# A change to a kernel

A Trainium2 kernel in raw Bass. Each change is traced through the code before it is run; then its result is given, and at the end why.

## The inputs

From the reference program:

~~~python
D_MODEL = 1024
BATCH = 1
SEQ = 256
DEPTH = 1
CTX_LEN = 256
GRID_W = 64
D_CONV = 1024
CONV_W = 3
N_Q_HEADS = 8
N_KV_HEADS = 2
HEAD_DIM = 128
GROUP = N_Q_HEADS // N_KV_HEADS
ROPE_THETA = 10000.0
D_FF = 2816
Q_BLOCK = 128
EPS = 1e-6
N_MOD = 9
Q_W = N_Q_HEADS * HEAD_DIM
KV_W = N_KV_HEADS * HEAD_DIM
PIECE_WIDTHS = (D_CONV, D_CONV, D_CONV, Q_W, KV_W, KV_W, 2 * D_MODEL)
D_IN = int(sum(PIECE_WIDTHS))
SPLITS = tuple(int(s) for s in np.cumsum(PIECE_WIDTHS)[:-1])
N_HEADS = 8
HEAD_DIM_2 = 64
N_KV = 2
GROUP_2 = N_HEADS // N_KV
ROT_DIM = HEAD_DIM_2 // 4
ROPE_THETA_2 = 500000.0
CMP_BLOCK = 32
CMP_STRIDE = 16
CMP_HIDDEN = 4 * HEAD_DIM_2
SEL_BLOCK = 64
SEL_TOPK = 16
WINDOW = 512
N_NSA_BRANCHES = 3
ATTN_WIDTH = N_HEADS * HEAD_DIM_2
KV_WIDTH = N_KV * HEAD_DIM_2
POOL_WIDTH = 512
POOL_WINDOWS = (2, 4, 8, 16)
POOL_GROUP = POOL_WIDTH // len(POOL_WINDOWS)
D_FF_2 = 4 * D_MODEL
IN_WIDTH = sum(IN_SIZES)
NEG_INF = -1e30
FORCE_SCORE = 1e4
def setup_inputs(seed=0):
    out = dict(first_inputs(seed))
    for name, value in second_inputs(seed + 1).items():
        if name != "x":
            out[name + "_2"] = value
    return out
def setup_inputs(seed=0):
    import zlib
    import numpy as np
    out = dict(_drawn_inputs(seed))
    spreads = {}
    factors = {'ctx': 5.715,
     'norm1_g': 3.085,
     'norm3_g': 3.623,
     'q_norm_g': 8.0,
     'k_norm_g': 8.0,
     'cmp_pe_k_2': 64.0,
     'cmp_pe_v_2': 8.0}
    for name, (base, spread) in spreads.items():
        noise = np.random.default_rng([zlib.crc32(name.encode()), seed]).standard_normal(out[name].shape)
        drawn = base * np.exp(spread * noise) if base else spread * noise
        out[name] = __import__('jax').numpy.asarray(drawn.astype(out[name].dtype))
    for name, factor in factors.items():
        out[name] = (out[name] * factor).astype(out[name].dtype)
    return out
~~~

## The kernel

This version passes the check below. Parts that the changes do not touch are left out, as marked.

~~~python
import itertools
from contextlib import ExitStack
import concourse.bass as bass
from concourse import mybir
F32 = mybir.dt.float32
F32R = mybir.dt.float32r
ACT = mybir.ActivationFunctionType
ALU = mybir.AluOpType
AX_X = mybir.AxisListType.X
ds = bass.ds
P = 128
D = 1024
KD = D // P
S = 256
CTX = 256
NB = S + CTX
TT = S // P
EPS = 1e-6
SUMMED = KD - 2
D_FF = 2816
SLABS = (8, 8, 6)
HQ, HKV, HD = 8, 2, 128
# ... lines 23 to 31 left out
MOD_QUARTERS = 4
MOD_FRONT = 2 * MOD_QUARTERS
# ... lines 34 to 38 left out
H2, G2, R2H, DH = 8, 2, 4, 64
C2_KC = H2 * DH
C2_KS = C2_KC + 2 * G2 * DH
C2_KW = C2_KS + 2 * G2 * DH
C2_GATE = C2_KC + 6 * G2 * DH
C2_POOL = C2_GATE + 3 * H2
C2_MERGE = C2_POOL + 512
CB, CS = 32, 16
NC = (S - CB) // CS + 1
NCP = 16
CH = 4 * DH
# ... lines 50 to 57 left out
K_CMUL = K_CADD + TT * NC
K_CNT = K_CMUL + TT * NC
K_SUM = K_CNT + len(POOLS) * PAD
K_END = K_SUM + 32
V_C, V_N1, V_N2, V_N3, V_F1, V_MIX, V_MLP, V_F2 = 0, *(KD * i for i in range(2, 9))
V_CONV = 9 * KD
V_PS = V_CONV + 3 * KD
V_QG = V_PS + 4
# ... lines 66 to 70 left out
L_POOL = KD * 3 * H2
L_W2 = L_POOL + len(POOLS) * P
L_END = L_W2 + 2 * 2 * DH
STAGES = (("ffn1", 34), ("k", 1), ("v", 1), ("q", 4), ("gates", 8), ("conv", 8), ("bg", 4), ("merge", 8),
          ("wout", 4), ("ffn2", 34), ("kcvc", 1), ("ksvs", 1), ("kwvw", 1), ("q2", 2), ("pool", 2),
          ("gates2", 8), ("merge2", 4), ("wout2", 4), ("ff", 32))
FIRST = {}
_n = 0
for _name, _units in STAGES:
    FIRST[_name] = _n
    _n += _units
UNITS = _n
# ... lines 83 to 88 stand in the diff
            return ctx.enter_context(nc.sbuf_tensor(name, shape, dt))
        def sem(name):
            return ctx.enter_context(nc.semaphore(name))
        raw = sb("raw", [P, 2, SLOT])
        w_hi = sb("w_hi", [P, 2, SLOT], F32R)
        w_lo = sb("w_lo", [P, 2, SLOT], F32R)
        wide_scr = sb("wide_scr", [P, 2, SLOT])
        x = sb("x", [P, KD, NB])
        x_hi = sb("x_hi", [P, KD, NB], F32R)
        x_lo = sb("x_lo", [P, KD, NB], F32R)
        h_hi = sb("h_hi", [P, KD, NB], F32R)
        h_lo = sb("h_lo", [P, KD, NB], F32R)
# ... lines 101 to 105 left out
        ones = sb("ones", [P, P])
# ... lines 107 to 118 left out
        q_scale = sb("q_scale", [P, HQ * TT])
# ... lines 120 to 129 left out
        wg_hi = sb("wg_hi", [P, KD, 3 * H2], F32R)
        wg_lo = sb("wg_lo", [P, KD, 3 * H2], F32R)
        g_tok = sb("g_tok", [P, TT, 3 * H2])
        hid = sb("hid", [P, 2, 2, G2 * NCP])
        kc_r = sb("kc_r", [P, 2, NC])
        vc_tok = sb("vc_tok", [P, G2, DH])
        pc = sb("pc", [P, TT, P])
        sc_c = sb("sc_c", [P, TT, NC])
        tick = sb("tick", [P, 1])
        table = sb("table", [P, 1])
        ps_u = ctx.enter_context(nc.psum_tensor("ps_u", [P, 4, 512], F32))
        ps_a = ctx.enter_context(nc.psum_tensor("ps_a", [P, 4, 512], F32))
# ... lines 142 to 145 left out
        w_pool = late_w[:, L_POOL:L_W2].rearrange("p (i n) -> p i n", i=4)
# ... lines 147 to 151 left out
        q_sq = scr[:, 4 * NB:8 * NB].rearrange("p (h n) -> p h n", h=HQ)
# ... lines 153 to 159 left out
        mixed = scr[:, 0:2 * NB].rearrange("p (i n) -> p i n", i=4)
        pooled = x[:, 4:8, S:NB]
# ... lines 162 to 166 left out
        cmp_k = scr[:, 7 * NB:8 * NB].rearrange("p (l g c) -> p l g c", l=CS, g=G2)
        cmp_v = s1[:, 0, :].rearrange("p (l g c) -> p l g c", l=CS, g=G2)
        cmp_in = (cmp_k, cmp_v)
        g_feat = s1[0:3 * H2, 1, 0:S]
        hid_parts = q_cur
# ... lines 172 to 180 stand in the diff
        swap1 = cst[:, K_R1:K_R1 + P]
        swap2 = cst[:, K_R2:K_R2 + P]
        cos1, sin1, cos2, sin2 = (cst[:, k:k + S] for k in (K_C1, K_S1, K_C2, K_S2))
        cadd = cst[:, K_CADD:K_CADD + TT * NC].rearrange("p (t c) -> p t c", t=TT)
        cmul = cst[:, K_CMUL:K_CMUL + TT * NC].rearrange("p (t c) -> p t c", t=TT)
        eps = cst[:, K_EPS:K_EPS + 1]
        def vcol(v, m):
            return vec[:, v + m:v + m + 1] if isinstance(m, int) else vec[:, ds(m + v, 1)]
# ... lines 189 to 191 left out
        x_landed = [sem("tokens_landed0"), sem("tokens_landed1")]
# ... lines 193 to 206 left out
        ones_ready = sem("ones_ready")
# ... lines 208 to 210 left out
        sq_sums = sem("squares_summed")
# ... lines 212 to 250 left out
        qk_done = sem("qk_done")
        top_done = sem("top_done")
        nb_ready = sem("neg_top_ready")
        exp_done = sem("exp_done")
# ... lines 255 to 285 left out
        rope2_done = sem("rope2_done")
        k2_zeroed = sem("k2_lo_zeroed")
# ... lines 288 to 293 left out
        pool_copied = sem("pool_copied")
# ... lines 295 to 297 left out
        mixed_done = sem("pool_mixed")
        ph_done = sem("pool_hi_done")
# ... lines 300 to 311 left out
        def _(sp):
            def load(pr, k, kcs):
                sp.wait_ge(l_ready, 4 * pr + (2 * k + 2))
                cols = slice(0, kcs * 2 * P)
                sp.dma_start(raw[:, k % 2, cols], a["stream"][2 * pr + k, :, cols]).then_inc(raw_landed[k % 2], LANDED)
            def units(first, count, kcs=KD):
                with sp.Fori(0, count // 2) as p:
                    for j in range(2):
                        load(p, first + j, kcs)
                if count % 2:
                    load(0, first + count - 1, kcs)
            def run(first, end):
# ... lines 324 to 334 stand in the diff
                if n < 4:
                    sp.wait_ge(mod_done, MOD_FRONT + n - 3)
                elif n < MOD_SUMMED + 4:
                    sp.wait_ge(mod_added, 4 * (n - 3))
                else:
                    sp.wait_ge(mod_done, MOD_FRONT + n - MOD_SUMMED - 3)
                mod_load(MOD_FRONT + n, n % 4)
            for n in range(MOD_RIDE):
                load(0, 2 + n, KD)
# ... lines 344 to 350 left out
            def cmp_weights(i):
                for c in range(2):
                    ins = sp.dma_start(cmp_w[i][:, c, :], a["cmp_w"][2 * i + c])
                    ins.then_inc(cmp_landed[i], 16)
            run(FIRST["ffn2"], FIRST["ffn2"] + 4)
            sp.wait_ge(drained, FIRST["wout"] + 2)
# ... lines 357 to 360 left out
            sp.wait_ge(xl_ready, 4 * KD)
            cmp_weights(1)
            run(FIRST["kcvc"] + 4, UNITS)
            for i in range(4):
                chunks = slice(2 * i, 2 * i + 2)
                sp.wait_ge(x_normed, 2 * i + 2)
                sp.dma_start(out[:, chunks, :], x[:, chunks, 0:S]).then_inc(stored, 16)
            sp.wait_ge(stored, 16 * 4)
        @block.gpsimd
        def _(pool):
            def sums(n, width):
                for kc in range(1, SUMMED):
                    pool.wait_ge(sq_ready, KD * n + kc + 1)
                    if kc > 1:
                        pool.wait_ge(sq_sums, (SUMMED - 1) * n + kc - 1)
                    pool.tensor_tensor(sq[:, 0, 0:width], sq[:, 0, 0:width], sq[:, kc, 0:width], ALU.add).then_inc(sq_sums, 1)
# ... lines 377 to 388 left out
            def pool_group(i):
                w = POOLS[i]
                first = 7 * i
                pool.wait_ge(pool_copied, i // 2 + 1)
                if i:
                    pool.wait_ge(pooled_ready, i)
                pool.tensor_copy(p_pad[:, PAD:PAD + S], pooled[:, i, :]).then_inc(pool_steps, 1)
                pool.wait_ge(pool_steps, first + 1)
                width, step = 1, 0
                bufs = (s1[:, 0, :], s1[:, 1, :])
                while width < w:
# ... lines 400 to 404 left out
                    pool.wait_ge(pool_steps, first + 1 + step)
                    width *= 2
                sums_w, res = bufs[(step - 1) % 2], bufs[step % 2]
                cnt = cst[:, K_CNT + i * PAD:K_CNT + (i + 1) * PAD]
                pool.tensor_tensor(res[:, 0:PAD], sums_w[:, PAD:2 * PAD], cnt, ALU.mult)
                pool.tensor_scalar(res[:, PAD:S], sums_w[:, 2 * PAD:PAD + S], 1.0 / w, None, ALU.mult)\
# ... lines 411 to 417 stand in the diff
                pool_group(r)
            sums(4, S)
            sums(5, S)
        @block.scalar
# ... lines 422 to 429 stand in the diff
                act.wait_ge(halves_done, 4 * pr + (2 * k + half + 1))
                cols = slice(half * HALF, (half + 1) * HALF)
                act.activation(w_hi[:, k % 2, cols], raw[:, k % 2, cols], ACT.Copy).then_inc(h_ready, 1)
            def splits(pr, k):
                split(pr, k, 0)
                split(pr, k, 1)
            def done(pr, k):
                act.wait_ge(halves_done, 4 * pr + (2 * k + 6))
            def bank(k, t, n=S):
                return ps_u[:, 2 * (k % 2) + t, 0:n]
# ... lines 440 to 443 left out
            def token_squares(half):
                for kc in range(4 * half, 4 * half + 4):
                    act.wait_ge(x_landed[half], 16)
# ... lines 447 to 449 left out
            def roots(n, tiles, width=D):
                act.wait_ge(stat_done, n + 1)
                act.activation(root[:, 0:tiles], ps_a[:, 3, 0:tiles], ACT.Sqrt, bias=eps, scale=1.0 / width)\
                   .then_inc(root_done, 1)
            def norm_hi(i, n, shift):
                for kc in range(KD):
                    act.wait_ge(z_ready, 8 * i + kc + 1)
                    for s, cols in segs(n):
                        if shift is None:
                            ins = act.activation(x_hi[:, kc, cols], sq[:, kc, cols], ACT.Copy)
                        else:
                            ins = act.activation(x_hi[:, kc, cols], sq[:, kc, cols], ACT.Identity,
                                                 bias=mods[:, shift * KD + kc, s:s + 1])
                    ins.then_inc(xh_ready, 1)
            def squares(pr, k, m, n, gain=None):
                act.wait_ge(drained, 2 * pr + (k + 3))
                for t in range(2):
                    if gain is not None:
                        act.activation(sq[:, m + t, S:NB], x[:, m + t, 0:S], ACT.Square, scale=vcol(gain, m + t))
                    act.activation(sq[:, m + t, 0:n], x[:, m + t, 0:n], ACT.Square).then_inc(sq_ready, 1)
            def out_step(pr, k0, i, n, gain=None, last=True, more=True):
# ... lines 471 to 490 left out
            def swiglu(base, count, n, gain):
                def slab(pr, k, c, chunks, last):
                    with act.Fori(0, chunks // 2) as p:
                        for j in range(2):
# ... lines 495 to 498 left out
                            act.activation(h_hi[:, 2 * p + j, 0:n], t1[:, j, 0:n], ACT.Copy).then_inc(hh_done, 1)
# ... lines 500 to 508 left out
            act.activation(wg_hi[:], wg, ACT.Copy).then_inc(wg_done, 1)
# ... lines 510 to 521 left out
            act.activation(root[:, 0:8], ps_a[:, 1, 8:16], ACT.Sqrt, bias=eps, scale=1.0 / HD).then_inc(kroot_done, 1)
# ... lines 523 to 540 left out
            act.activation(root[:, 16:32], ps_a[:, 1, 16:32], ACT.Sqrt, bias=eps, scale=1.0 / HD).then_inc(qroot_done, 1)
# ... lines 542 to 547 left out
            def head1_hi(h):
                act.wait_ge(pv_done, h + 1)
                act.activation(h_hi[:, h, S:NB], ps_a[:, 2, 0:S], ACT.Copy).then_inc(oh_ready, 1)
            def head1(pr, i, first=False):
# ... lines 552 to 554 left out
                for qt in range(TT):
                    act.wait_ge(nb_ready, 2 * h + (qt + 1))
                    act.activation(probs[:, qt, :], ps_a[:, qt, :], ACT.Exp, bias=neg_top[:, qt:qt + 1],
                                   scale=q_scale[:, ds(2 * h + qt, 1)], accum_out=total[:, qt:qt + 1]).then_inc(exp_done, 1)
                split(pr, k + 2, 0)
                done(pr, k)
                act.activation(s1[:, i % 2, 0:S], bank(k, 0), ACT.Copy).then_inc(cg_copied, 1)
# ... lines 562 to 571 left out
            with act.Fori(0, 2) as p:
                for j in range(2):
                    k = FIRST["bg"] + j
                    split(p, k + 2, 0)
                    for t in range(2):
                        act.wait_ge(y_done, 4 * p + (2 * j + t + 1))
                        act.activation(h_hi[:, 4 * p + (2 * j + t), 0:S], t1[:, t, 0:S], ACT.Copy).then_inc(yh_done, 1)
                    split(p, k + 2, 1)
            head1_hi(HQ - 1)
            with act.Fori(0, 4) as p:
                for j in range(2):
# ... lines 583 to 585 left out
                    act.activation(x_hi[:, 2 * p + j, 0:S], t1[:, j, 0:S], ACT.Copy).then_inc(zh_done, 1)
# ... lines 587 to 594 left out
            splits(0, FIRST["kcvc"] + 1)
# ... lines 596 to 599 left out
            def queries(g):
                done(0, k + 3 + g)
                for t in range(2):
                    for b in range(2):
                        ins = act.activation(q2[g * DH:(g + 1) * DH, 2 * t + b, :],
                                             ps_u[b * DH:(b + 1) * DH, 2 * ((k + 3 + g) % 2) + t, 0:S],
                                             ACT.Copy, scale=float(DH) ** -0.5)
                ins.then_inc(kv2_copied, 1)
            def hidden_parts(i):
                act.wait_ge(hid_done, i + 1)
                act.activation(hid_parts[:, i, :], ps_a[:, 0, i * CH:(i + 1) * CH], ACT.Copy).then_inc(parts_copied, 1)
            def gelu():
                act.wait_ge(hid_turned, 1)
                act.activation(hid[:], ps_a[:, 0, 0:4 * G2 * NCP].rearrange("p (i h c) -> p i h c", i=2, h=2), ACT.Gelu_apprx_tanh)\
                   .then_inc(gelu_done, 1)
            splits(0, k + 2)
            act.wait_ge(gt_done, 1)
            act.activation(g_feat, ps_a[0:3 * H2, 1, 0:S], ACT.Sigmoid).then_inc(gt_sig, 1)
            splits(0, k + 3)
            act.wait_ge(gt_turned, 1)
            act.activation(g_tok[:], ps_a[:, 1, 0:TT * 3 * H2].rearrange("p (t c) -> p t c", t=TT), ACT.Copy).then_inc(gt_ready, 1)
            hidden_parts(0)
            splits(0, k + 4)
            hidden_parts(1)
            def keys_hi():
                act.wait_ge(rope2_done, 2)
                for g in range(G2):
                    for half in range(2):
                        act.activation(k2_st[half * DH:(half + 1) * DH, 0, g, :, :],
# ... lines 629 to 641 stand in the diff
            for g in range(G2):
                split(0, k + 5 + g, 0)
                queries(g)
# ... lines 645 to 656 stand in the diff
                   .then_inc(pta_ready, 1)
            def exps(h):
                act.wait_ge(masked, 3 * h + 3)
                for qt, rows in ((0, probs_lo), (1, probs_hi)):
                    for b in range(2):
# ... lines 662 to 666 left out
                ins.then_inc(exp_done, 1)
            def gates_out(r, g):
                kg = FIRST["gates2"] + g
                done(r, kg)
                act.activation(gates2[:, 2 * r + g, :, :], ps_u[:, 2 * (kg % 2):2 * (kg % 2) + 2, 0:S], ACT.Copy)\
                   .then_inc(g2_copied, 1)
            def head_hi(h, r, g):
                act.wait_ge(pv_done, HQ + h + 1)
                act.activation(h_hi[g * DH:(g + 1) * DH, r, 0:S], ps_a[g * DH:(g + 1) * DH, 2, 0:S], ACT.Copy)\
                   .then_inc(oh_ready, 1)
            def head(h, r, g, before, first=False):
                kg = FIRST["gates2"] + g
                if not first:
                    turned_probs(h - 1)
                exps(h)
                split(r, kg + 2, 0)
                if not first:
                    head_hi(h - 1, *before)
# ... lines 685 to 692 stand in the diff
            head(5, 2, 1, (2, 0))
            head(6, 3, 0, (2, 1))
            head(7, 3, 1, (3, 0))
# ... lines 696 to 702 stand in the diff
            def gate_sigmoids(u):
                act.activation(gates2[:, 2 * u:2 * u + 2, :, :], gates2[:, 2 * u:2 * u + 2, :, :], ACT.Sigmoid).then_inc(g2_done, 1)
            gate_sigmoids(0)
            for u in range(4):
                k = FIRST["merge2"] + u
# ... lines 708 to 712 left out
                act.activation(x_hi[:, 2 * u:2 * u + 2, 0:S], t1[:, 0, :].rearrange("p (m n) -> p m n", m=2), ACT.Copy)\
                   .then_inc(zh_done, 1)
            for i in range(4):
# ... lines 716 to 720 left out
                for t in range(2):
                    act.activation(x_hi[:, m + t, S:NB], x[:, m + t, 0:S], ACT.Identity, scale=vcol(V_MLP, m + t)).then_inc(xh_ready, 1)
# ... lines 723 to 726 left out
            def relu2(pr, k, c, last):
                with act.Fori(0, 2) as p:
                    for j in range(2):
# ... lines 730 to 733 left out
                        for t in range(2):
                            act.wait_ge(prod_done, c + 4 * p + (2 * j + t + 1))
                            act.activation(h_hi[:, 4 * p + (2 * j + t), 0:S], t1[:, t, 0:S], ACT.Copy).then_inc(hh_done, 1)
                        split(pr + p, k + j + 2, 1)
                for i in range(4):
                    out_step(pr, k + 4, i, S, None, last, not (last and i >= 2))
# ... lines 740 to 744 left out
        def _(dve):
            dve.memset(ones[:], 1.0).then_inc(ones_ready, 1)
# ... lines 747 to 749 left out
            dve.memset(one_col[:], 0.0).then_inc(ones_ready, 1)
            dve.memset(pc[:], 0.0).then_inc(ones_ready, 1)
            dve.memset(tick[:], 0.0).then_inc(o1_done, 1)
            dve.memset(vc_tok[:], 0.0).then_inc(ones_ready, 1)
            dve.wait_ge(ones_ready, 4)
            for v in range(2):
                dve.memset(one_col[:, v, v:v + 1], 1.0).then_inc(ones_ready, 1)
            def split(pr, k, half):
                if half == 0:
                    dve.wait_ge(drained, 2 * pr + k)
                cols = slice(half * HALF, (half + 1) * HALF)
                dve.wait_ge(h_ready, 4 * pr + (2 * k + half + 1))
                dve.tensor_tensor(w_lo[:, k % 2, cols], raw[:, k % 2, cols], w_hi[:, k % 2, cols].bitcast(F32),
                                  ALU.subtract).then_inc(l_ready, 1)
            def splits(pr, k):
                split(pr, k, 0)
                split(pr, k, 1)
            def done(pr, k):
                dve.wait_ge(halves_done, 4 * pr + (2 * k + 6))
# ... lines 769 to 807 left out
            def spread(n, tiles):
                dve.wait_ge(root_done, n + 1)
                dve.reciprocal(rstd[:, 0:tiles], root[:, 0:tiles]).then_inc(recip_done, 1)
                dve.wait_ge(recip_done, n + 1)
                for t in range(tiles):
                    ins = dve.tensor_scalar(t1[:, 0, t * P:(t + 1) * P], ident, rstd[:, t:t + 1], None, ALU.mult)
                ins.then_inc(diag_done, 1)
            def norm_lo(n, i, width, scale, shift, at=0, between=None):
# ... lines 816 to 822 left out
                def lo(kc):
                    dve.wait_ge(xh_ready, 8 * i + kc + 1)
                    for s, cols in segs(width):
                        hi = x_hi[:, kc, cols].bitcast(F32)
                        if shift is None:
                            ins = dve.tensor_tensor(x_lo[:, kc, cols], sq[:, kc, cols], hi, ALU.subtract)
                        else:
                            ins = dve.scalar_tensor_tensor(x_lo[:, kc, cols], sq[:, kc, cols],
# ... lines 831 to 841 left out
            def modulated(i, scale):
                return lambda kc, s: am[:, i, kc, s:s + 1]
            def plain(v):
                return lambda kc, s: vcol(v, kc)
            def add_out(pr, k, m, n, gate, b=None):
                done(pr, k)
# ... lines 848 to 856 left out
            def out_step(pr, k0, i, n, gate, last=True, more=True):
                hurry = last and more and i >= 2
# ... lines 859 to 862 left out
                    split(pr, k0 + i + 1, 1)
                if more and not hurry:
                    split(pr, k0 + i + 2, 1)
            dve.wait_ge(vec_ready, 1)
            spread(0, 4)
# ... lines 868 to 875 stand in the diff
            def swiglu(base, count, n, i):
                def gate(m, s):
                    return gate_half[:, i, m, s:s + 1]
                def pair(pr, k, c, m, j):
                    split(pr, k + 2, 0)
# ... lines 881 to 883 left out
                    dve.tensor_tensor(h_lo[:, m, 0:n], t1[:, j, 0:n], h_hi[:, m, 0:n].bitcast(F32), ALU.subtract).then_inc(drained, 1)
# ... lines 885 to 889 left out
                def outs(pr, k, last):
                    for o in range(4):
                        out_step(pr, k, o, n, gate, last)
# ... lines 893 to 1004 left out
            def head1(pr, i, first=False):
                k, h = FIRST["conv"] + i, 2 * pr + i
                dve.wait_ge(qk_done, h + 1)
# ... lines 1008 to 1016 left out
                dve.wait_ge(exp_done, 2 * h + 2)
# ... lines 1018 to 1025 left out
                dve.tensor_scalar(t1[:, 0, 0:S], u_pad[:, 0:S], vcol(V_CONV, h), None, ALU.mult).then_inc(conv_terms, 1)
# ... lines 1027 to 1087 left out
            spread(3, 4)
# ... lines 1089 to 1092 left out
            done(0, k)
            for t in range(2):
                dve.memset(cmp_in[t][:, :, :, NC:NCP], 0.0)
                for g in range(G2):
                    for j in range(2):
                        rows = slice(j * DH, (j + 1) * DH)
                        src = ps_u[g * DH:(g + 1) * DH, 2 * (k % 2) + t, j * CS:j * CS + NC * CS]
                        pos = pec[rows, t * CB + j * CS:t * CB + (j + 1) * CS]
                        ins = dve.tensor_tensor(cmp_in[t][rows, :, g, 0:NC], src.rearrange("p (c l) -> p l c", l=CS),
                                                pos.unsqueeze(2).broadcast_to([DH, CS, NC]), ALU.add)
                ins.then_inc(cmp_ready if t == 0 else drained, 1)
            split(0, k + 2, 1)
            for kc in range(KD):
                ins = dve.scalar_tensor_tensor(x[:, kc, 0:S], x[:, kc, 0:S], vcol(V_F1, kc), ps_a[:, 2, 0:S], ALU.mult, ALU.mult)
            ins.then_inc(x_scaled, 1)
            for b in range(2):
                split(0, k + 3 + b, 0)
                done(0, k + 1 + b)
# ... lines 1111 to 1113 left out
            def rope2(n, rows, bank_cols, cos, sin, dst=None):
                dve.wait_ge(rope2_swapped, n + 1)
                if n:
                    dve.wait_ge(rope2_done, n)
                width = rows.shape[-1]
                dve.tensor_tensor(t1[:, 0, 0:width], rows, cos, ALU.mult)
                dve.tensor_tensor(t1[:, 1, 0:width], bank_cols, sin, ALU.mult).then_inc(rope2_terms, 1)
                dve.wait_ge(rope2_terms, n + 1)
                dve.tensor_tensor(rows if dst is None else dst, t1[:, 0, 0:width], t1[:, 1, 0:width], ALU.add)\
                   .then_inc(rope2_done, 1)
            def queries(g):
                split(0, k + 5 + g, 0)
                dve.wait_ge(kv2_copied, g + 1)
                dve.drain().then_inc(drained, 1)
                split(0, k + 5 + g, 1)
            def keys_lo():
                dve.wait_ge(k2_hi, 2 * G2)
                for g in range(G2):
                    rows = slice(g * DH, (g + 1) * DH)
                    dve.tensor_tensor(k2_st[rows, 1, g, :, :], kk2[rows, :].rearrange("p (b n) -> p b n", b=2),
                                      k2_st[rows, 0, g, :, :].bitcast(F32), ALU.subtract).then_inc(k2_stacked, 1)
            def cmp_keys_lo():
                dve.wait_ge(k2_hi, 4 * G2)
                for g in range(G2):
                    rows = slice(g * DH, (g + 1) * DH)
                    dve.tensor_tensor(kc_st[rows, 1, g, 0:NC], kc_r[rows, 1, :], kc_st[rows, 0, g, 0:NC].bitcast(F32), ALU.subtract)\
                       .then_inc(k2_stacked, 1)
            def queries_lo(r):
                dve.wait_ge(q2_hi, G2 * (r + 1))
                for g in range(G2):
                    rows, others = slice(g * DH, (g + 1) * DH), slice((1 - g) * DH, (2 - g) * DH)
                    dve.tensor_tensor(q2_st[others, 2 * r + g, :], q2[rows, r, :], q2_st[rows, 2 * r + g, :].bitcast(F32), ALU.subtract)\
# ... lines 1146 to 1182 stand in the diff
            def maxima(h, first):
                dve.wait_ge(qk_done, HQ + h + 1)
                if not first:
                    dve.wait_ge(p_ready, 2 * HQ + h)
                lo = ps_a[:, 1, 0:2 * P].rearrange("p (b n) -> p b n", b=2)
# ... lines 1188 to 1190 left out
                dve.tensor_tensor(sc_c[:], ps_a[:, 1, 2 * P:2 * P + TT * 16].rearrange("p (t c) -> p t c", t=TT)[:, :, 0:NC],
# ... lines 1192 to 1196 left out
            def turned_probs(h):
                dve.wait_ge(t_done, 2 * HQ + h + 1)
                dve.tensor_copy(probs_t[:, 0:4:2, 0:P], ps_a[:, 3, 0:2 * P].rearrange("p (k q) -> p k q", k=2))
                dve.tensor_copy(q_cur[:, 1, :], ps_a[:, 3, 2 * P:4 * P]).then_inc(ptd_ready, 1)
            def scaled(h, r, g):
                dve.wait_ge(exp_done, 2 * HQ + h + 1)
# ... lines 1203 to 1215 left out
                for qt in range(TT):
                    ins = dve.tensor_scalar(pc[:, qt, 0:NC], sc_c[:, qt, :], inv2[:, qt, 0:1], None, ALU.mult)
                ins.then_inc(p_ready, 1)
            def head_lo(h, r, g):
                dve.wait_ge(oh_ready, HQ + h + 1)
                rows = slice(g * DH, (g + 1) * DH)
                dve.tensor_tensor(h_lo[rows, r, 0:S], ps_a[rows, 2, 0:S], h_hi[rows, r, 0:S].bitcast(F32), ALU.subtract)\
                   .then_inc(o2_done, 1)
# ... lines 1224 to 1231 stand in the diff
                if not first:
                    head_lo(h - 1, *before)
# ... lines 1234 to 1243 stand in the diff
                dve.wait_ge(ph_done, 2 * i + 2)
                dve.tensor_tensor(h_lo[:, i, S:NB], mixed[:, i, :], h_hi[:, i, S:NB].bitcast(F32), ALU.subtract)\
                   .then_inc(pl_done, 1)
            head_lo(7, 3, 1)
            for u in range(4):
# ... lines 1249 to 1251 left out
                done(0, k)
                for t in range(2):
                    dve.tensor_tensor(t1[:, t, :].rearrange("p (m n) -> p m n", m=2), gates2[:, two, t, :],
# ... lines 1255 to 1259 left out
                dve.tensor_tensor(x_lo[:, two, 0:S], t1[:, 0, :].rearrange("p (m n) -> p m n", m=2),
                                  x_hi[:, two, 0:S].bitcast(F32), ALU.subtract).then_inc(drained, 1)
            dve.wait_ge(x_scaled, 1)
            for i in range(4):
# ... lines 1264 to 1266 left out
                for t in range(2):
                    dve.wait_ge(xh_ready, 8 * 4 + m + t + 1)
                    dve.scalar_tensor_tensor(x_lo[:, m + t, S:NB], x[:, m + t, 0:S], vcol(V_MLP, m + t),
                                             x_hi[:, m + t, S:NB].bitcast(F32), ALU.mult, ALU.subtract).then_inc(xl_ready, 1)
                split(0, k + 2, 1)
            spread(4, 2)
# ... lines 1273 to 1275 left out
            def relu2(pr, k, c, last):
                with dve.Fori(0, 2) as p:
                    for j in range(2):
                        split(pr + p, k + j + 2, 0)
                        done(pr + p, k + j)
# ... lines 1281 to 1299 left out
        def _(pe):
            def turn(dst, src, n=P):
                return pe.transpose(dst, src, ident[0:n, 0:n])
            def stat(n, tiles):
                for kc in (*range(SUMMED, KD), 0):
                    if kc == 0:
                        pe.wait_ge(sq_sums, (SUMMED - 1) * (n + 1))
                    else:
                        pe.wait_ge(sq_ready, KD * n + kc + 1)
                    for t in range(tiles):
                        ins = pe.matmul(ps_a[:, 3, t:t + 1], sq[:, kc, t * P:(t + 1) * P], ones[:, 0:1],
                                        start=(kc == SUMMED and t == 0), stop=(kc == 0 and t == tiles - 1))
                ins.then_inc(stat_done, 1)
            def spread(n, tiles):
                pe.wait_ge(diag_done, n + 1)
                pe.matmul(ps_a[:, 2, 0:tiles * P], ones[:], t1[:, 0, 0:tiles * P], start=True, stop=True).then_inc(rb_done, 1)
# ... lines 1316 to 1342 left out
            def unit(pr, k, operand, n=S, kcs=KD, ready=None, b=None, lag=2, parts=1):
# ... lines 1344 to 1346 left out
                for i in range(kcs):
# ... lines 1348 to 1352 left out
                    for t in range(2):
                        dst = ps_u[:, 2 * b + t, part * n:(part + 1) * n]
# ... lines 1355 to 1362 left out
            def from_x(n):
                return lambda kc, t: (x_hi[:, kc, 0:n], x_lo[:, kc, 0:n])
            def from_h(n):
                return lambda kc, t: (h_hi[:, kc, 0:n], h_lo[:, kc, 0:n])
            def both_h(kc, t):
                cols = slice(t * S, (t + 1) * S)
                return h_hi[:, kc, cols], h_lo[:, kc, cols]
# ... lines 1370 to 1373 left out
            def swiglu(base, i, n):
# ... lines 1375 to 1388 left out
                            if behind == MOD_QUARTERS - 1 and c < MOD_SUMMED // MOD_QUARTERS:
                                mod_sum(c)
                            if k + o == MOD_SUMMED + 2:
                                late(MOD_SUMMED)
                else:
# ... lines 1394 to 1410 stand in the diff
                late(n)
            stat(1, 4)
            for n in itertools.islice(late_units, 2):
                late(n)
            spread(1, 4)
# ... lines 1416 to 1422 left out
            for t in range(HKV):
                for c in range(4):
                    at = 8 + 4 * t + c
                    ins = pe.matmul(ps_a[:, 1, at:at + 1], s1[:, t, c * P:(c + 1) * P], ones[:, 0:1], start=True, stop=True)
# ... lines 1427 to 1437 left out
            for t in range(HKV):
                pe.matmul(ps_a[:, 2 + t, :], ones[:], t1[:, t, :], start=True, stop=True).then_inc(krb_done, 1)
# ... lines 1440 to 1445 left out
            def q_stat(i):
                pe.wait_ge(q_squared, 2 * i + 2)
                for h in range(2 * i, 2 * i + 2):
                    for t in range(TT):
                        at = 16 + TT * h + t
                        ins = pe.matmul(ps_a[:, 1, at:at + 1], q_sq[:, h, t * P:(t + 1) * P], ones[:, 0:1], start=True, stop=True)
# ... lines 1452 to 1469 left out
            def scores1(h, j, g, first=False):
                pe.wait_ge(qcur_ready, h + 1)
                if not first:
                    pe.wait_ge(exp_done, 2 * h)
                for qt in range(TT):
                    ins = pe.matmul(ps_a[:, qt, :], q_cur[:, j, qt * P:(qt + 1) * P], k_all[:, g, :], start=True, stop=True)
                ins.then_inc(qk_done, 1)
# ... lines 1477 to 1536 left out
            def hidden(i):
# ... lines 1538 to 1543 left out
                for l in range(CS):
                    part = slice(l % 4 * G2 * NCP, (l % 4 + 1) * G2 * NCP)
                    ins = pe.matmul(ps_a[part, 0, i * CH:(i + 1) * CH], cmp_in[i][:, l, :, :].rearrange("p g c -> p (g c)"),
                                    cmp_w[i][:, l // 8, (l % 8) * CH:(l % 8 + 1) * CH], start=(l < 4), stop=(l >= CS - 4))
                ins.then_inc(hid_done, 1)
            def swap_rows(rows, b):
                pe.matmul(ps_a[:, b, 0:rows.shape[-1]], swap2, rows, start=True, stop=True).then_inc(rope2_swapped, 1)
            unit(0, k + 1, from_x(S))
            pe.wait_ge(gt_sig, 1)
            for t in range(TT):
                ins = turn(ps_a[:, 1, t * 3 * H2:(t + 1) * 3 * H2], g_feat[:, t * P:(t + 1) * P], 3 * H2)
# ... lines 1555 to 1561 left out
            for b in range(2):
                swap_rows(kk2[:, b * S:(b + 1) * S], 2 + b)
# ... lines 1564 to 1569 left out
            for i in range(2):
                for half in range(2):
                    c = (2 * i + half) * G2 * NCP
                    ins = pe.matmul(ps_a[:, 0, c:c + G2 * NCP], hid_parts[:, i, half * P:(half + 1) * P], sum_parts, start=True, stop=True)
# ... lines 1574 to 1576 left out
            for g in range(G2):
                for half in range(2):
                    ins = pe.matmul(ps_a[g * DH:(g + 1) * DH, 0, 128:128 + NC], w2c[:, 0, half, :],
                                    hid[:, 0, half, g * NCP:g * NCP + NC], start=(half == 0), stop=(half == 1))
            ins.then_inc(cmp_done, 1)
            for g in range(G2):
                for half in range(2):
                    ins = pe.matmul(ps_a[0:NC, 0, 256 + g * DH:256 + (g + 1) * DH], hid[:, 1, half, g * NCP:g * NCP + NC],
                                    w2c[:, 1, half, :], start=(half == 0), stop=(half == 1))
# ... lines 1586 to 1602 stand in the diff
                    pe.wait_ge(k2_stacked, 2 * G2)
                else:
                    pe.wait_ge(exp_done, 2 * HQ + h)
                q = [q2_st[:, h, qt * P:(qt + 1) * P] for qt in range(TT)]
                lo = ps_a[:, 1, 0:2 * P].rearrange("p (b n) -> p b n", b=2)
                hi = ps_a[:, 0, :].rearrange("p (b n) -> p b n", b=2)
                for a in range(2):
                    pe.matmul(lo, q[0], k2_st[:, a, g, :, 0:P], start=(a == 0), stop=(a == 1))
                for qt in range(TT):
                    for a in range(2):
                        pe.matmul(ps_a[:, 1, 2 * P + qt * 16:2 * P + qt * 16 + 16], q[qt], kc_st[:, a, g, :],
                                  start=(a == 0), stop=(a == 1))
                for a in range(2):
                    ins = pe.matmul(hi, q[1], k2_st[:, a, g, :, :], start=(a == 0), stop=(a == 1))
                ins.then_inc(qk_done, 1)
            def turns(h, first=False):
                pe.wait_ge(p_ready, 2 * HQ + h + 1)
                if first:
                    pe.wait_ge(rope2_done, 7)
# ... lines 1622 to 1632 left out
            def weighted(h):
                pe.wait_ge(pta_ready, HQ + h + 1)
                pe.wait_ge(ptd_ready, HQ + h + 1)
# ... lines 1636 to 1640 left out
            def head(h, g, second=False):
# ... lines 1642 to 1645 left out
                        weighted(h - 1)
                unit(0, FIRST["gates2"] + h, from_x(S), ready=weighted_within)
            scores(0, 0, first=True)
            unit(0, FIRST["gates2"], from_x(S))
            for h in range(1, H2):
# ... lines 1651 to 1658 stand in the diff
            mix(2)
            mix(3)
            weighted(7)
            def rows_done(kc):
                pe.wait_ge(o2_done, 2 * kc + 2)
# ... lines 1664 to 1670 left out
            def ff_in(kc, t):
                return x_hi[:, kc, S:NB], x_lo[:, kc, S:NB]
            def spread_within(kc):
                if kc == 2:
                    spread(4, 2)
# ... lines 1676 to 1680 left out
            stat(4, 2)
# ... lines 1682 to 1691 left out
            stat(5, 2)
            keep_busy(2)
            spread(5, 2)
def constants():
# ... lines 1696 to 1725 left out
    last = np.arange(NC) * CS + CB - 1
# ... lines 1727 to 1729 left out
        seen = last[None, :] <= q[:, None]
# ... lines 1731 to 1734 left out
    t[:, K_SUM:K_SUM + G2 * NCP] = np.tile(np.eye(G2 * NCP, dtype=f), (P // (G2 * NCP), 1))
    t[:, K_EPS] = EPS
    return t
def lay_out(i):
# ... lines 1739 to 1806 left out
    tokens = np.concatenate([np.asarray(i["x"][0]), np.asarray(i["ctx"][0])]).T.reshape(KD, P, NB).transpose(1, 0, 2)
# ... lines 1808 to 1820 left out
~~~

## The check

Each version is built for the chip and then run in the instruction-level simulator with its race detector on. The run must end, and the outputs must be finite and agree with the reference within bounds. A version can fail by a data race, a semaphore race, a deadlock, NaN or inf, wrong values, a read of memory that it has not written, or a refusal by the build. The simulator fills memory that was never written with NaN and refuses most reads of bytes that still belong to an earlier tile.

## Change 1, to the kernel above

~~~diff
--- before.py
+++ after.py
@@ -83,6 +83,7 @@
 SLOT = KD * 2 * P
 HALF = SLOT // 2
 LANDED = 16
+SWAP_BANKS = (2, 3, 0, 3)
 def program(nc, a, out):
     with ExitStack() as ctx:
         def sb(name, shape, dt=F32):
@@ -172,9 +173,9 @@
         sum_parts = cst[:, K_SUM:K_SUM + G2 * NCP]
         cmp_w = (wide_scr[:], sq[:].rearrange("p (c k) n -> p c (k n)", c=2))
         q2 = x[:, 0:4, S:NB]
-        q2_st = x_hi[:, :, S:NB]
-        kc_st = h_hi[:, 4, 0:2 * G2 * NCP].rearrange("p (a g c) -> p a g c", a=2, g=G2)
-        k2_st = x_lo[:, :, S:NB].rearrange("p (a g b) n -> p a g b n", a=2, g=G2)
+        q2_st = h_hi[:, 4:8, :].rearrange("p r (g n) -> p (r g) n", g=G2)
+        kc_st = h_hi[:, 3, S:S + 2 * G2 * NCP].rearrange("p (a g c) -> p a g c", a=2, g=G2)
+        k2_st = h_lo[:, 4:8, :].rearrange("p (a g) (b n) -> p a g b n", a=2, b=2)
         r_ff = q_cur[:, 0, :]
         gates2 = sq[:].rearrange("p m (a n) -> p m a n", a=2)
         ident = cst[:, K_ID:K_ID + P]
@@ -324,11 +325,14 @@
                 units(first, end - first)
             def mod_load(u, slot):
                 sp.dma_start(mod_slots[slot], a["mods"][u]).then_inc(mod_landed[slot], LANDED)
+            for i in range(2):
+                sp.dma_start(x[:, 4 * i:4 * i + 4, :], a["tokens"][:, 4 * i:4 * i + 4, :]).then_inc(x_landed[i], 16)
             for u in range(4):
                 mod_load(u, u)
-            load(0, 0, KD)
             for u in range(4, MOD_FRONT):
                 sp.wait_ge(mod_done, u - 3)
+                if u == MOD_FRONT - 1:
+                    load(0, 0, KD)
                 mod_load(u, u - 4)
             load(0, 1, KD)
             def riding_load(n):
@@ -411,7 +415,11 @@
                     .then_inc(pool_steps, 6 - step)
                 pool.wait_ge(pool_steps, first + 7)
                 pool.tensor_tensor(pooled[:, i, :], res[:, 0:S], pooled[:, i, :], ALU.subtract).then_inc(pooled_ready, 1)
+            for g in range(G2):
+                pool.memset(k2_st[(1 - g) * DH:(2 - g) * DH, 1, g, :, :].bitcast(F32), 0.0)
+            pool.memset(kc_st.bitcast(F32), 0.0).then_inc(k2_zeroed, 1)
             for r in range(4):
+                pool.wait_ge(qk_done, HQ + 2 * r + 1)
                 if r == 0:
                     pool.wait_ge(hid_done, 2)
                     pool.wait_ge(gt_ready, 1)
@@ -422,8 +430,6 @@
         def _(act):
             act.dma_start(vec[:], a["vectors"]).then_inc(vec_landed, 16)
             act.dma_start(cst[:, 0:K_R1], a["consts"][:, 0:K_R1]).then_inc(ident_landed, 16)
-            for i in range(2):
-                act.dma_start(x[:, 4 * i:4 * i + 4, :], a["tokens"][:, 4 * i:4 * i + 4, :]).then_inc(x_landed[i], 16)
             def split(pr, k, half):
                 if half == 0:
                     act.wait_ge(raw_landed[k % 2], LANDED * pr + LANDED * (k // 2 + 1))
@@ -629,13 +635,13 @@
                                        kk2[g * DH:(g + 1) * DH, :].rearrange("p (b n) -> p b n", b=2), ACT.Copy).then_inc(k2_hi, 1)
             def cmp_keys_hi():
                 act.wait_ge(k2_zeroed, 1)
-                act.wait_ge(rope2_done, 5)
+                act.wait_ge(rope2_done, 3)
                 for g in range(G2):
                     for half in range(2):
                         act.activation(kc_st[half * DH:(half + 1) * DH, 0, g, 0:NC], kc_r[g * DH:(g + 1) * DH, 1, :], ACT.Copy)\
                            .then_inc(k2_hi, 1)
             def queries_hi(r):
-                act.wait_ge(rope2_done, 3 + r if r < 2 else 4 + r)
+                act.wait_ge(rope2_done, 4 + r)
                 for g in range(G2):
                     rows = slice(g * DH, (g + 1) * DH)
                     act.activation(q2_st[rows, 2 * r + g, :], q2[rows, r, :], ACT.Copy).then_inc(q2_hi, 1)
@@ -645,12 +651,19 @@
                 split(0, k + 5 + g, 1)
                 if g == 0:
                     gelu()
+            def pool_in(i):
+                split(0, k + 7 + i, 0)
+                done(0, k + 5 + i)
+                b = (k + 5 + i) % 2
+                act.activation(pooled[:, 2 * i:2 * i + 2, :], ps_u[:, 2 * b:2 * b + 2, 0:S], ACT.Copy).then_inc(pool_copied, 1)
+                split(0, k + 7 + i, 1)
             keys_hi()
-            splits(0, k + 7)
+            pool_in(0)
+            cmp_keys_hi()
             queries_hi(0)
-            cmp_keys_hi()
             queries_hi(1)
-            splits(0, k + 8)
+            pool_in(1)
+            queries_hi(2)
             def turned_probs(h):
                 act.wait_ge(t_done, 2 * HQ + h + 1)
                 act.activation(probs_t[:, :, P:2 * P], ps_a[:, 2, :].rearrange("p (k q) -> p k q", k=4), ACT.Copy)\
@@ -685,8 +698,7 @@
                 gates_out(r, g)
                 split(r, kg + 2, 1)
             head(0, 0, 0, None, first=True)
-            for r in range(2, R2H):
-                queries_hi(r)
+            queries_hi(3)
             with act.Fori(0, 2) as p:
                 head(2 * p + 1, p, 1, (p, 0))
                 head(2 * p + 2, p + 1, 0, (p, 1))
@@ -696,7 +708,8 @@
             turned_probs(7)
             for i in range(4):
                 act.wait_ge(mixed_done, i + 1)
-                act.activation(mixed[:, i, :], ps_a[:, i % 2, 0:S], ACT.Identity, scale=vcol(V_PS, i)).then_inc(ph_done, 1)
+                act.activation(mixed[:, i, :], ps_a[:, i // 2, i % 2 * S:(i % 2 + 1) * S], ACT.Identity, scale=vcol(V_PS, i))\
+                   .then_inc(ph_done, 1)
                 act.wait_ge(ph_done, 2 * i + 1)
                 act.activation(h_hi[:, i, S:NB], mixed[:, i, :], ACT.Copy).then_inc(ph_done, 1)
             head_hi(7, 3, 1)
@@ -868,8 +881,8 @@
             modulation(0, 1, 0)
             scale_of(0, 1, V_N1)
             dve.wait_ge(scale_ready, 1)
-            splits(0, 0)
             def after_scales():
+                splits(0, 0)
                 modulation(1, 0, 1)
             norm_lo(0, 0, NB, modulated(0, 1), 0, between=after_scales)
             splits(0, 1)
@@ -1146,37 +1159,32 @@
                        .then_inc(q2_stacked, 1)
             def pool_in(i):
                 split(0, k + 7 + i, 0)
-                done(0, k + 5 + i)
-                b = (k + 5 + i) % 2
-                dve.tensor_copy(pooled[:, 2 * i:2 * i + 2, :], ps_u[:, 2 * b:2 * b + 2, 0:S]).then_inc(pool_copied, 1)
+                dve.wait_ge(pool_copied, i + 1)
                 dve.drain().then_inc(drained, 1)
-                split(0, k + 7 + i, 1)
             queries(0)
             for b in range(2):
                 rope2(b, kk2[:, b * S:(b + 1) * S], ps_a[:, 2 + b, 0:S], cos2, sin2)
             dve.wait_ge(v2_turned, 1)
             dve.tensor_copy(v2_tok, ps_a[:, 1, :].rearrange("p (b k n) -> p b k n", b=2, k=2)).then_inc(v2_ready, 1)
             queries(1)
-            for g in range(G2):
-                dve.memset(k2_st[(1 - g) * DH:(2 - g) * DH, 1, g, :, :].bitcast(F32), 0.0)
-            dve.memset(kc_st.bitcast(F32), 0.0).then_inc(k2_zeroed, 1)
             keys_lo()
             dve.wait_ge(cmp_done, 2)
             dve.tensor_copy(kc_r[:, 0, :], ps_a[:, 0, 128:128 + NC]).then_inc(kc_raw, 1)
             dve.tensor_copy(vc_tok[0:NC, :, :], ps_a[0:NC, 0, 256:256 + G2 * DH].rearrange("p (g d) -> p g d", g=G2))\
                .then_inc(kc_raw, 1)
             pool_in(0)
-            for r in range(2):
-                rope2(2 + r, q2[:, r, :], ps_a[:, 2 + r % 2, 0:S], cos2, sin2)
+            split(0, k + 7, 1)
             last = CB - 1
             dve.wait_ge(kc_raw, 2)
-            rope2(4, kc_r[:, 0, :], ps_a[:, 1, 0:NC], cos2[:, last:S:CS], sin2[:, last:S:CS], kc_r[:, 1, :])
+            rope2(2, kc_r[:, 0, :], ps_a[:, 1, 0:NC], cos2[:, last:S:CS], sin2[:, last:S:CS], kc_r[:, 1, :])
+            def rope_q(r):
+                rope2(3 + r, q2[:, r, :], ps_a[:, SWAP_BANKS[r], 0:S], cos2, sin2)
+            rope_q(0)
+            cmp_keys_lo()
+            rope_q(1)
             queries_lo(0)
-            cmp_keys_lo()
-            queries_lo(1)
+            rope_q(2)
             pool_in(1)
-            for r in range(2, 4):
-                rope2(3 + r, q2[:, r, :], ps_a[:, 2 + r % 2, 0:S], cos2, sin2)
             dve.wait_ge(gt_ready, 1)
             g_head = g_tok[:].rearrange("p t (b h) -> p t b h", b=3)
             diag = cst[:, K_MASK:K_MASK + P].unsqueeze(1).broadcast_to([P, 2, P])
@@ -1224,8 +1232,10 @@
             def head(h, r, g, before, first=False):
                 kg = FIRST["gates2"] + g
                 maxima(h, first)
-                if not first:
-                    split(0, FIRST["gates2"] + h + 1, 1)
+                split(0, FIRST["gates2"] + h + 1, 1)
+                if first:
+                    rope_q(3)
+                else:
                     turned_probs(h - 1)
                 scaled(h, r, g)
                 split(r, kg + 2, 0)
@@ -1234,10 +1244,11 @@
                 dve.wait_ge(g2_copied, h + 1)
                 dve.tensor_copy(tick[:], eps).then_inc(drained, 1)
             head(0, 0, 0, None, first=True)
-            for r in range(2, R2H):
-                queries_lo(r)
+            queries_lo(1)
             for h in range(1, H2):
                 head(h, h // 2, h % 2, ((h - 1) // 2, (h - 1) % 2))
+                if h in (2, 4):
+                    queries_lo(1 + h // 2)
             split(0, FIRST["gates2"] + H2 + 1, 1)
             turned_probs(7)
             for i in range(4):
@@ -1394,17 +1405,28 @@
                     with pe.Fori(0, 2) as s:
                         slab(s, s * 6, base, SLABS[0])
                     slab(2, 0, base + 24, SLABS[2])
+            def keep_busy_front(n):
+                for _ in range(n):
+                    pe.matmul(ps_u[:, 3, 0:P], ones[:], ones[:], start=True, stop=True)
             pe.drain().then_inc(halves_done, 4)
+            pe.wait_ge(ones_ready, 1)
+            keep_busy_front(22)
             pe.wait_ge(ones_ready, 6)
             pe.wait_ge(pad_ready, 3)
-            for u in range(MOD_FRONT):
+            def front_mod(u):
                 mod(u, u // MOD_QUARTERS, u % MOD_QUARTERS, u % 4, LANDED * (u // 4 + 1), 0)
-                if u == 3:
-                    stat(0, 4)
-                if u == 5:
-                    spread(0, 4)
-            for _ in range(20):
-                pe.matmul(ps_u[:, 3, 0:P], ones[:], ones[:], start=True, stop=True)
+            front_mod(0)
+            keep_busy_front(4)
+            front_mod(1)
+            keep_busy_front(4)
+            stat(0, 4)
+            front_mod(2)
+            spread(0, 4)
+            front_mod(3)
+            for u in range(4, MOD_FRONT):
+                keep_busy_front(4)
+                front_mod(u)
+            keep_busy_front(6)
             swiglu(FIRST["ffn1"], 0, NB)
             late_units = iter(range(MOD_SUMMED + 1, MOD_RIDE))
             for n in itertools.islice(late_units, 3):
@@ -1586,17 +1608,16 @@
             ins.then_inc(cmp_done, 1)
             unit(0, k + 5, from_x(S))
             pe.wait_ge(kv2_copied, 2)
-            for r in range(2):
-                pe.wait_ge(rope2_done, r + 1)
-                swap_rows(q2[:, r, :], 2 + r % 2)
             pe.wait_ge(v2_ready, 1)
             pe.wait_ge(kc_raw, 2)
             swap_rows(kc_r[:, 0, :], 1)
+            pe.wait_ge(rope2_done, 2)
+            for r in range(3):
+                swap_rows(q2[:, r, :], SWAP_BANKS[r])
             unit(0, k + 6, from_x(S))
-            for r in range(2, 4):
-                pe.wait_ge(rope2_done, r + 1)
-                swap_rows(q2[:, r, :], 2 + r % 2)
             pe.wait_ge(rope2_done, 5)
+            swap_rows(q2[:, 3, :], SWAP_BANKS[3])
+            pe.wait_ge(rope2_done, 6)
             def scores(h, g, first=False):
                 pe.wait_ge(q2_stacked, h + 1)
                 if first:
@@ -1651,8 +1672,8 @@
                 head(h, h % 2, second=(h == 1))
             def mix(i):
                 pe.wait_ge(pooled_ready, i + 1)
-                pe.wait_ge(ph_done, 2 * i - 3) if i >= 2 else pe.wait_ge(exp_done, 2 * HQ + H2)
-                pe.matmul(ps_a[:, i % 2, 0:S], w_pool[:, i, :], pooled[:, i, :], start=True, stop=True).then_inc(mixed_done, 1)
+                pe.wait_ge(exp_done, 2 * HQ + H2)
+                pe.matmul(ps_a[:, i // 2, i % 2 * S:(i % 2 + 1) * S], w_pool[:, i, :], pooled[:, i, :], start=True, stop=True).then_inc(mixed_done, 1)
             mix(0)
             mix(1)
             turns(7)
~~~

### Trace

1. Hunks in order.
- `SWAP_BANKS = (2, 3, 0, 3)`: ps_a banks for the query swaps.
- `q2_st` moves to `h_hi[:, 4:8, :]`, `kc_st` to `h_hi[:, 3, S:S+64]`, `k2_st` to `h_lo[:, 4:8, :]`.
- SP: token DMAs come here; `load(0, 0, KD)` moves to u = 7.
- Pool: takes the `k2_st`/`kc_st` memsets and `k2_zeroed`; new wait `qk_done >= HQ+2r+1`.
- ACT: token DMAs removed; `rope2_done` thresholds renumbered; new `pool_in` copies ps_u to `pooled`; `queries_hi` reordered; `mixed` reads ps_a `[i//2, half]`.
- DVE: `splits(0, 0)` goes into `after_scales`; `pool_in` only waits; memsets removed; rope order is keys, kc, q0..q3; `queries_lo` and one split move.
- PE: `keep_busy_front` on ps_u bank 3; `stat(0)`/`spread(0)` earlier; swaps reordered; `mix` loses its `ph_done` wait.

2. Shapes. `q2_st` is [P, 8, 256], index `2r+g` gives row 4+r, half g. `k2_st`: a=2, g=2, b=2, n=256. `kc_st`: columns 256..319 of row 3. All stay F32R. The three regions are disjoint from each other and from `h_hi[rows, r, 0:S]`, r < 4, written by `head_hi`.

3. Pool memsets: what orders them after earlier use of `h_lo[:, 4:8, :]` and `h_hi[:, 3, 256:320]`? They carry no wait of their own. Before them on Pool stand `sums(...)` and lines 377 to 388, left out. Since `stat(4, 2)` and `stat(5, 2)` come later, the norms before are 0..3, and DVE's `spread(3, 4)` stands just before the kcvc stage. `sums(n)` waits `sq_ready >= KD*n+kc+1` for kc 1..5, up to 8·3+6 = 30 for n = 3.

4. What does `sq_ready >= 30` imply? `squares(pr, k, m, n)` waits `drained >= 2pr+k+3` and increments twice per out step, so chunks 0..5 come from out steps 0, 1, 2. Chunks 6 and 7 (out step 3) are not summed by Pool: `SUMMED = KD - 2`, and PE's `stat` takes them directly. So Pool is released once out step 2 of ffn2's last slab has drained, while out step 3's unit may still run on PE.

5. Does that last unit read the bytes being zeroed? The out units use `from_h(n)`: `h_hi[:, kc, 0:n], h_lo[:, kc, 0:n]`. The last slab has `SLABS[2] = 6` chunks, kc 0..5. The memsets: g = 0 writes `k2_st[64:128, 1, 0]` = `h_lo[64:128, 6, :]`; g = 1 writes `h_lo[0:64, 7, :]`. Rows 6 and 7 are not read by the six-chunk slab; their last readers are slab 1's out units, which drained earlier. These two are closed. `kc_st` is `h_hi[:, 3, 256:320]`: row 3 is read, but columns 256+ only if n = NB.

6. Width of ffn2. `squares` with `gain` writes `sq[:, m+t, S:NB]` from `x[:, m+t, 0:S]` scaled, and then `sq[:, m+t, 0:n]`; with n = NB the second would overwrite the first, so the gained call has n = S. `spread(3, 4)` has four tiles at this boundary: two plain and two gained (V_F1 is used on `ps_a[:, 2, 0:S]` just after). So ffn2 runs at n = S and does not read columns 256+. Those columns of `h_hi` were written by `head1_hi` (`h_hi[:, h, S:NB]`) and read by the merge through `both_h`, both before wout and ffn2, and chained ahead of `sq_ready` 30. Closed, given that `sums(3)` precedes the memsets; that call is in the lines left out.

7. Memsets against later users. `cmp_keys_hi` waits `k2_zeroed >= 1`. `keys_lo` writes `k2_st[rows g, 1, g]`, the other partition half from the memset. PE `scores` waits `k2_stacked >= 4`, via `cmp_keys_lo`, `k2_hi >= 8`, `cmp_keys_hi`, `k2_zeroed`. The increment sits on the third memset only; the two earlier ones are on the same queue and were in the same form on DVE. The Trainium skill's "GPSIMD Engine Reference" states that each core works through instructions in FIFO order and that completion needs all eight cores, so the third completing implies the first two were executed by their cores. `keys_hi` writes rows 4, 5 of `h_lo` after `rope2_done >= 2`, well after ffn2.

8. Swap counts. PE order: kk0, kk1 (1, 2), kc (3), q0, q1, q2 (4, 5, 6), q3 (7). DVE `rope2(n)` waits n+1: kc n=2, `rope_q(r)` n=3+r. Matches. Banks: q0 to bank 2, q1 to bank 3 after `rope2_done >= 2` (kk reads done). q2 to bank 0 after `kc_raw >= 2`, both DVE reads of bank 0 done. q3 to bank 3 after `rope2_done >= 5` (q1 done). `scores(0)` writes banks 1, 0 after `rope2_done >= 6` (kc and q2 done). `turns(first)` waits 7. ACT thresholds: kc 3, queries 4+r. Consistent.

9. Deadlock test around units k+5, k+6, k+7. Unit k+6 needs DVE `split(k+6)` in `queries(1)`, done early. `done(0, k+5)` needs `halves_done >= 2(k+5)+6`, unit k+5 itself. ACT `pool_in(0)`: `split(k+7, 0)` waits `halves_done` first half of unit k+5; fine. DVE `pool_in(0)` waits `drained >= k+7`: queries(1) brings it there as before. ACT `pool_in(1)` follows `queries_hi(1)` (rope 5, DVE reaches it without it). DVE `pool_in(1)` follows `rope_q(2)`. PE reaches `scores(0)` with `q2_stacked >= 1` and `rope2_done >= 6`, both before DVE `pool_in(1)`.

10. `split(k+8, 1)`: FIRST gates2 = k+7 (kcvc+1+1+1+2+2), so head 0's `split(gates2+1, 1)` is it, after `maxima(0)`. Unit gates2 needs k+7's halves, not k+8's. `scores(1)` needs `q2_stacked >= 2`, from `queries_lo(0)` (two increments). `scores(2)` needs 3: `queries_lo(1)` after head 0. `scores(4)` needs 5: after head 2. `scores(6)`: after head 4. `q2_hi` 6 and 8 arrive by ACT head 0's end; `queries_hi(3)` waits rope 7, inside DVE head 0 after `maxima`. No cycle.

11. `queries_lo` inside the heads: it writes `q2_st[others, 2r+g]`, not read before its wait. `pooled` = `x[:, 4:8, S:NB]` is now written by ACT; its earlier contents were last read long before. `drained` after `pool_copied` frees the ps_u bank.

12. `mix`. mix 0, 1 write bank 0, mix 2, 3 bank 1. mix(0) increments `mixed_done` to 1; ACT then reads `ps_a[:, 0, 0:256]` after `turned_probs(7)`, which waits `t_done` from `turns(7)`, issued after mix(1). Matmuls complete in program order, so mix(1) is done: bank 0 is closed. Bank 1: mix(2) increments to 3; ACT at i = 2 waits `mixed_done >= 3` and reads `ps_a[:, 1, 0:256]`. mix(3) waits only `pooled_ready >= 4` and `exp_done`, then writes `ps_a[:, 1, 256:512]`. The old `ph_done` wait is gone, and nothing orders mix(3) against ACT's read of the same bank on all 128 partitions. The Trainium skill's "PSUM — Partial Sum Buffer" states that two engines on one bank and quadrant collide even at disjoint columns. In time, mix(3) usually follows mix(2) at once, while ACT first handles `turned_probs(7)` and i = 0, 1; but no semaphore makes it so.

13. Front: `keep_busy_front` waits `ones_ready >= 1`, met by several memsets on DVE's in-order queue, `ones` first. `splits(0, 0)` depends on `mod_done >= 4`, which PE reaches after `spread(0)`; `norm_lo` internals are left out.

14. Weighing. Counts, banks and reuse close except step 12: ACT's read of bank 1 and mix(3)'s write to it are unordered in the printed lines. The forecast is a PSUM bank race there.

Verdict before the run: it fails with a data race (chance of passing: 45 in 100).

### Result

The version failed with a data race.

~~~text
RaceCondition: Serialization hazard (Pool instruction with Q7 core 4 writing SBUF partitions 64-79 then Pool instruction with Q7 core 0 writing SBUF partitions 64-79): the earlier instruction is Pool instruction #33 and engine Pool is only synchronized with Pool instructions through #32 when the current instruction issues; two Q7 cores both reading, or both writing, the same 16 SBUF partitions at the same time can corrupt data and hang the Pool engine (seen on trn2 hardware). Make the Pool engine wait for the earlier instruction's completion before it issues the current one.
Earlier instruction:
I-562 :  PL TensorTensor wait:S[squares_summed]>=19 out=[dt.float32@sq_set:[[4096, 128], [1, 512]]] in=[dt.float32@sq_set:[[4096, 128], [1, 512]], dt.float32@sq_set+2560:[[4096, 128], [1, 512]]] op=AluOpType.add  update:S[squares_summed]++1
Current instruction:
I-563 :  PL Memset out=[dt.float32@h_lo_set+265216:[[4096, 64], [1, 512]]] mode=Const constant=0 
~~~

## Trying a fix

I-562 (#33), the last add of `sums(3)`, waits `squares_summed` 19 and raises it to 20. I-563 is the change's g = 0 memset, moved to Pool without a wait. Q7 cores count from an operand's start partition: core 4 serves partitions 64-79 in #33, core 0 serves them in the memset.

Queue order does not hold core 0 back, so step 7's argument fails. Pool must wait for `sq_sums` 20. The same slip follows: `kc_st`'s memset starts at partition 0, giving 64-79 back to core 4. Counting both `k2_st` memsets on `k2_zeroed` lets Pool wait for 2 and ACT for 3, keeping the zeroing on Pool.

Separately, step 12's `mix(3)` is unordered with ACT's bank 1 read; ACT should wait for each pair of mixes.

~~~diff
--- before.py
+++ after.py
@@ -416,6 +416,8 @@
                 pool.wait_ge(pool_steps, first + 7)
                 pool.tensor_tensor(pooled[:, i, :], res[:, 0:S], pooled[:, i, :], ALU.subtract).then_inc(pooled_ready, 1)
+            pool.wait_ge(sq_sums, (SUMMED - 1) * 4)
             for g in range(G2):
-                pool.memset(k2_st[(1 - g) * DH:(2 - g) * DH, 1, g, :, :].bitcast(F32), 0.0)
+                pool.memset(k2_st[(1 - g) * DH:(2 - g) * DH, 1, g, :, :].bitcast(F32), 0.0).then_inc(k2_zeroed, 1)
+            pool.wait_ge(k2_zeroed, 2)
             pool.memset(kc_st.bitcast(F32), 0.0).then_inc(k2_zeroed, 1)
             for r in range(4):
@@ -635,5 +637,5 @@
                                        kk2[g * DH:(g + 1) * DH, :].rearrange("p (b n) -> p b n", b=2), ACT.Copy).then_inc(k2_hi, 1)
             def cmp_keys_hi():
-                act.wait_ge(k2_zeroed, 1)
+                act.wait_ge(k2_zeroed, 3)
                 act.wait_ge(rope2_done, 3)
                 for g in range(G2):
@@ -708,5 +710,5 @@
             turned_probs(7)
             for i in range(4):
-                act.wait_ge(mixed_done, i + 1)
+                act.wait_ge(mixed_done, 2 * (i // 2) + 2)
                 act.activation(mixed[:, i, :], ps_a[:, i // 2, i % 2 * S:(i % 2 + 1) * S], ACT.Identity, scale=vcol(V_PS, i))\
                    .then_inc(ph_done, 1)
~~~

The waits for 20 and 2 order both changes of core mapping, and later full-width Pool work follows the second wait. `k2_zeroed` ends at 3, which ACT now requires. `mix(1)` and `mix(3)` do not wait for ACT's mixed reads, so counts 2 and 4 arrive without a cycle. The remaining risk is a fault that the early stop hid. Passing is likelier than not. Chance of passing: 77 in 100.

The patched version passed the check.

The run confirms that the check finds no hazard with all three hunks together; the patched version was not run on a chip. The wait for 20 removes the reported pair; the wait for 2 removes the second pair, the g = 0 memset and `kc_st`'s memset, which follows from the same rule but which no message reported. "step 7's argument fails" is too broad: the third memset's completion does imply the first two's; it does not keep cores apart. The `mixed_done` hunk was not tested alone; its count of 2 was already implied by `turned_probs(7)`.

## Why change 1 failed

The rule comes from the message: two Q7 cores must not both write, or both read, the same 16 partitions at once, here even in different tensors. On trn2 this has been seen to corrupt data and hang the engine, as the message says; whether the cores meet depends on timing, and this version was not run on a chip. The original kernel ran these memsets on DVE, without Q7 cores.

The trace in hindsight. The verdict foresaw a data race, but from another cause: step 12's unordered `mix(3)` write, not the reported pair. Step 3 saw that the memsets "carry no wait of their own" but tested only reuse of bytes; step 7 looked at later users and at completion of the three memsets, and passed over the warning, on the page it cites, that consecutive Pool instructions are no barrier.

Incomplete: step 14 weighs only "Counts, banks and reuse"; the Pool pair was open too. False: step 10, "6 and 8 arrive by ACT head 0's end": 8 comes from `queries_hi(3)`, after `head(0, ...)`.

Steps 3, 6 and 13 rested on left-out lines. The message settles step 6's doubt: `sums(3)` directly precedes the memset. Step 12's pair is ordered in the patched version; whether it alone would fail the check was not run.

To carry over. When an instruction moves to Pool, above all one whose partitions start at 64, check the Pool instructions before it, and those after, back and forward to a wait that orders them. If it and one of these put different Q7 cores on the same 16 partitions, both reading or both writing, even in different tensors, look for a wait on the earlier one's completion count.
